# Modulated transformer block: attention plus gated convolution, then convolutional gated feed-forward

A Trainium2 kernel in Tile, and a series of changes to it. Each change is traced through the code, then its result is given.

The kernel walks 204 weight slots: 48 for `w_in`, 16 for `w_out`, and then four segments of `w_up` followed by `w_down`. Each weight tile arrives through the `raw` buffers in the order of `consume`, is split two slots ahead into F32R parts `hi` and `lo`, and feeds matmuls that sum three products (high by high and the two cross terms) into PSUM banks of 512 columns. Modulation vectors are built beside the slots by `Ada` objects, on the tensor engine or the vector engine, from `w_ada` tiles that share the same `raw` queue. Tasks registered with `at` run at given slots for norms, attention heads, convolutions, gates and bank evacuation, ordered inside a slot by the classes in `cls`. Most intermediates live in 43 `t2k` slots, which become free at a tile's last access, and tracked reads and writes order the engines.

## The inputs

The reference program's inputs, by name, type and shape:

~~~text
x: float32 [1, 256, 2048]
c: float32 [1, 2048]
w_ada: float32 [1, 2048, 12288]
b_ada: float32 [1, 12288]
norm1_g: float32 [1, 2048]
w_in: float32 [1, 2048, 6144]
q_norm_g: float32 [1, 128]
k_norm_g: float32 [1, 128]
conv_w: float32 [1, 3, 1024]
conv_b: float32 [1, 1024]
attn_out_g: float32 [1, 1024]
conv_out_g: float32 [1, 1024]
w_out: float32 [1, 2048, 2048]
norm2_g: float32 [1, 2048]
w_ffn_up: float32 [1, 2048, 11264]
ffn_conv_w: float32 [1, 3, 11264]
ffn_conv_b: float32 [1, 11264]
w_ffn_down: float32 [1, 5632, 2048]
~~~

## The kernel

This version passes the check below.

~~~python
from contextlib import ExitStack
import concourse.bass as bass
import concourse.tile as tile
from concourse import mybir
from concourse.masks import make_identity
from concourse._compat import with_exitstack
F32 = mybir.dt.float32
F32R = mybir.dt.float32r
AF = mybir.ActivationFunctionType
ALU = mybir.AluOpType
AX = mybir.AxisListType
P = 128
D = 2048
S = 256
NK = D // P
ATT = 1024
HD = 128
NH = 8
DFF = 5632
EPS = 1e-6
SCALE = HD ** -0.5
NEG = -1e30
SH1, SC1, G1, SH2, SC2, G2 = range(6)
CFG = {'ada': [[3, 12, 512, False, 51, 12], [3, 0, 512, True, 58, 2], [2, 0, 1024, False, 24, 17],
         [0, 4, 512, True, 5, 6], [2, 8, 1024, False, 28, 20], [1, 8, 1024, False, 7, 15], [4, 4, 512, True, 38, 9],
         [5, 0, 1024, False, 86, 25], [4, 8, 512, False, 46, 13], [0, 2, 256, False, 0, 7], [1, 2, 256, True, 0, 6],
         [4, 0, 512, True, 49, 1], [1, 4, 512, False, 2, 6], [0, 8, 512, True, 11, 8], [3, 4, 512, True, 36, 8],
         [0, 12, 512, False, 15, 9], [4, 12, 512, False, 60, 10], [5, 8, 1024, False, 107, 10]],
 'bufs': [43, 10, 5, 3, 2],
 'turns': [['k', 0, 2], ['c', 0, 2], ['g', 0, 2], ['x', 0, 2], ['v', 0, 2], ['q', 0, 2], ['v', 2, 4], ['x', 2, 4],
           ['k', 2, 4], ['q', 2, 4], ['c', 2, 4], ['g', 2, 4], ['g0', 4, 8], ['x0', 4, 8], ['k0', 4, 8],
           ['v1', 4, 8], ['x1', 4, 8], ['g1', 4, 8], ['q1', 4, 8], ['c1', 4, 8], ['q0', 4, 8], ['v0', 4, 8],
           ['k1', 4, 8], ['c0', 4, 8], ['k0', 8, 16], ['q0', 8, 16], ['q1', 8, 16], ['v0', 8, 16], ['k1', 8, 16],
           ['c0', 8, 16], ['v1', 8, 16], ['x0', 8, 16], ['g0', 8, 16], ['c1', 8, 16], ['x1', 8, 16],
           ['g1', 8, 16]],
 'fill': [[3, 8]],
 'fill_at': [0, 3, 1],
 'tr3': 1,
 'split': [4, 8],
 'segs': [8, 5, 5, 4],
 'heads': [1, 4, 4, 2, 0, 4, 3, 0],
 'head_steps': [1, 1, 2, 3, 4],
 'conv': [[1, 2, 2, 5, 4, 6, 7, 8], [2, 3, 3, 3, 2, 3, 2, 6]],
 'qk': [[2, 6], [0, 7]],
 'norms': [50, 55],
 'x1': 54,
 'fcols': 3,
 'hold': [3, 2, 0],
 'evac': [4, 0, 0],
 'sq': [4, 6, 0],
 'tr': [5, 6, 1],
 'part': 0,
 'up': [[1, 3], [1, 3], [0, 0], [2, 2]],
 'gate': [-21, -14, -2, -11],
 'cls': {'add': 2,
         'h2_rest': 0,
         'att_n': 1,
         'qk_norm': 0,
         'out_norm': 0,
         'cols': -1,
         'conv_q': 1,
         'att_q': 0,
         'up_gate': 2,
         'hold_a': 0,
         'spread': 2,
         'conv_m': 2,
         'ffn_cols': 2,
         'h_chunks': -1,
         'evac_a': -1,
         'evac_down': 1,
         'conv_p': -1,
         'up_conv': 2,
         'att_p': 2,
         'ss_part': 2,
         'up_sum': 0,
         'sq_out': 1,
         'att_s': -1,
         'tr_out': 1,
         'evac': 1,
         'qk_stat': 0,
         'load_x': 0,
         'att_t': 1,
         'att_o': 2,
         'gate_down': 2,
         'conv_g': 0,
         'conv_c': 2,
         'evac_in': 0,
         'qk_root': 0,
         'evac_out': 1},
 'la': 2,
 'h_act': True,
 'h_lag': 1,
 'hi_late': [2, 3, 4, 5, 6, 7, 8, 10, 12, 15, 18, 19, 27, 31, 42, 44, 49, 50, 52, 53, 54, 56, 57, 63, 67, 70, 71,
             75, 76, 78, 80, 82, 86, 89, 90, 92, 93, 95, 96, 98, 100, 107, 108, 109, 110, 113, 115, 117, 118, 119,
             120, 123, 126, 128, 129, 130, 133, 135, 136, 137, 138, 140, 143, 146, 147, 148, 154, 155, 158, 159,
             162, 164, 166, 167, 171, 172, 174, 175, 176, 177, 178, 179, 180, 182, 184, 185, 189, 190, 194, 196]}
@with_exitstack
def tile_block(
    ctx: ExitStack,
    tc: tile.TileContext,
    x, c, w_ada, b_ada, norm1_g, w_in, q_norm_g, k_norm_g, conv_w, conv_b,
    attn_out_g, conv_out_g, w_out, norm2_g, w_up, fcw, fcb, w_down, out,
):
    nc = tc.nc
    mm = nc.tensor.matmul
    act = nc.scalar.activation
    V = nc.vector
    const = ctx.enter_context(tc.tile_pool(name="const", bufs=1))
    sb = ctx.enter_context(tc.tile_pool(name="sb", bufs=1))
    ps = ctx.enter_context(tc.tile_pool(name="ps", bufs=1, space=bass.MemoryType.PSUM))
    ctx.enter_context(tc.manual_schedule())
    def bank(name):
        return ps.tile([P, 512], F32, tag="b", bufs=8, name=name)
    def t2k(name, dt=F32):
        return sb.tile([P, 512], dt, tag="t2k", bufs=N_T2K, name=name)
    def t1k(name, dt=F32):
        return sb.tile([P, 256], dt, tag="t1k", bufs=N_T1K, name=name)
    def small(n, name):
        return sb.tile([P, n], F32, tag="small", bufs=16, name=name, padded_shape=[P, 32])
    def t4k(name):
        return sb.tile([P, 1024], F32, tag="t4k", bufs=N_T4K, name=name)
    N_T2K, N_T1K, N_RAW, N_HL, N_T4K = CFG["bufs"]
    def rows(name, srcs):
        n = sum(r for _, r in srcs)
        t = const.tile([n, P], F32, name=name)
        at = 0
        for src, r in srcs:
            nc.scalar.dma_start(t[at:at + r, :], src)
            at += r
        return t, n
    def by_p(v):
        return v.rearrange("(r p) -> r p", p=P)
    vc, _ = rows("vc", [(by_p(c[0]), 16)])
    vb, nb = rows("vb", [(by_p(norm1_g[0]), 16), (by_p(b_ada[0]), 96)])
    ident = const.tile([P, P], F32, name="ident")
    make_identity(nc, ident)
    ones = const.tile([P, P], F32, name="ones")
    nc.vector.memset(ones, 1.0)
    c32 = const.tile([P, P], F32, name="c32")
    nc.vector.memset(c32, 1.0 / 32.0)
    mask = const.tile([P, 384], F32, name="mask")
    nc.gpsimd.memset(mask, 0.0)
    for a in (0, 256):
        nc.gpsimd.affine_select(out=mask[:, a:a + 128], in_=mask[:, a:a + 128],
                                compare_op=ALU.is_ge, fill=NEG, base=0,
                                pattern=[[-1, 128]], channel_multiplier=1)
    def to_cols(v, n, name):
        p = bank("pv_" + name)
        nc.tensor.transpose(p[:, :n], v[:n, :], ident[:n, :n])
        t = const.tile([P, n], F32, name=name)
        V.tensor_copy(t, p[:, :n])
        return t
    def rsqrt_a(ss, n, scale):
        m, t = small(n, "rsm"), small(n, "rst")
        V.tensor_scalar(m, ss, scale, EPS, op0=ALU.mult, op1=ALU.add)
        act(t, m, AF.Sqrt)
        return m, t
    def rsqrt_b(r, m, t):
        V.reciprocal(out=r, in_=t)
        V.scalar_tensor_tensor(out=t, in0=r, scalar=-0.5, in1=r, op0=ALU.mult, op1=ALU.mult)
        V.tensor_tensor(out=t, in0=t, in1=m, op=ALU.mult)
        V.scalar_tensor_tensor(out=r, in0=t, scalar=1.5, in1=r, op0=ALU.add, op1=ALU.mult)
    def rsqrt(r, ss, n, scale):
        rsqrt_b(r, *rsqrt_a(ss, n, scale))
    pending, ready = [], []
    def want(issue):
        pending.append(issue)
    def load_next():
        if pending:
            t = sb.tile([P, 4, 512], F32, tag="raw", bufs=N_RAW, name="raw")
            pending.pop(0)(t)
            ready.append(t)
    def take():
        t = ready.pop(0)
        return t
    def w_load(w, k0, nk, cols):
        def issue(t):
            if len(cols) == 1:
                a, n = cols[0]
                nc.sync.dma_start(
                    t[:, :nk, :n], w[0, k0 * P:(k0 + nk) * P, a:a + n].rearrange("(k p) f -> p k f", p=P))
            else:
                at = 0
                for a, n in cols:
                    nc.sync.dma_start(
                        t[:, :nk, at:at + n],
                        w[0, k0 * P:(k0 + nk) * P, a:a + n].rearrange("(k p) f -> p k f", p=P))
                    at += n
        return issue
    splits, halfway = [], []
    def split_hi(nk):
        t = take()
        hi = sb.tile([P, 4, 512], F32R, tag="hi", bufs=N_HL, name="hi")
        act(hi[:, :nk], t[:, :nk], AF.Copy)
        halfway.append((t, hi, nk))
    def split_lo():
        t, hi, nk = halfway.pop(0)
        lo = sb.tile([P, 4, 512], F32R, tag="lo", bufs=N_HL, name="lo")
        V.tensor_tensor(out=lo[:, :nk], in0=t[:, :nk], in1=hi[:, :nk].bitcast(F32), op=ALU.subtract)
        splits.append((hi, lo))
        load_next()
    csil = const.tile([P, NK], F32, name="csil")
    crep = const.tile([P, NK, 32], F32, name="crep")
    A1 = const.tile([P, NK], F32, name="A1")
    B1 = const.tile([P, NK], F32, name="B1")
    A2 = const.tile([P, NK], F32, name="A2")
    B2 = const.tile([P, NK], F32, name="B2")
    class Ada:
        def __init__(self, part, c0, n, pe):
            self.part, self.c0, self.n, self.pe = part, c0, n, pe
            self.rows = 2048 // n
            self.tiles = NK // self.rows
            self.nch = n // P
            self.acc = None
        def want(self, r):
            a = self.part * D + self.c0 * P
            k0 = r * self.rows
            def issue(t):
                nc.sync.dma_start(self.view(t), w_ada[0, k0 * P:(k0 + self.rows) * P, a:a + self.n]
                                  .rearrange("(k p) f -> p k f", p=P))
            return issue
        def view(self, t):
            return t.rearrange("p a b -> p (a b)").rearrange("p (k f) -> p k f", f=self.n)
        def consume(self, r):
            t = self.view(take())
            if r == self.tiles - 1 and self.gate():
                a = self.part * D + self.c0 * P
                self.bias = []
                for i in range(0, self.n, 512):
                    b = t2k(f"gb{self.part}_{self.c0}")
                    nc.sync.dma_start(b[0:1, :], b_ada[0:1, a + i:a + i + 512])
                    self.bias.append(b)
            if r == 0:
                what = f"ada{self.part}_{self.c0}"
                self.acc = (bank(what) if self.pe else t4k(what) if self.n > 512 else t2k(what))[:, :self.n]
            for j in range(self.rows):
                i = self.rows * r + j
                if self.pe:
                    q = 32 * (j % 4)
                    mm(self.acc[q:q + 32, :], crep[:, i, :], t[:, j, :],
                       start=(r == 0 and j < 4), stop=(r == self.tiles - 1 and j >= self.rows - 4),
                       tile_position=(0, q))
                elif i == 0:
                    V.tensor_scalar(self.acc, t[:, j, :], csil[:, i:i + 1], None, op0=ALU.mult)
                else:
                    V.scalar_tensor_tensor(out=self.acc, in0=t[:, j, :], scalar=csil[:, i:i + 1],
                                           in1=self.acc, op0=ALU.mult, op1=ALU.add)
            load_next()
        def gate(self):
            return self.part in (G1, G2)
        def evac(self):
            if self.pe:
                ev = t2k(f"adae{self.part}_{self.c0}")[:, :self.n]
                act(ev, self.acc, AF.Copy)
                self.acc = ev
            if self.gate():
                for i, b in enumerate(self.bias):
                    a = self.acc[0:1, i * 512:(i + 1) * 512]
                    V.scalar_tensor_tensor(out=a, in0=b[0:1, :], scalar=32.0 if self.pe else 1.0, in1=a,
                                           op0=ALU.mult, op1=ALU.add)
        def cols(self):
            m = self.nch
            z = small(8, "adaz")[:, :m]
            for h in range(0, m, 4):
                n = min(4, m - h)
                p = bank(f"adac{self.part}_{self.c0}")
                for k in range(n):
                    nc.tensor.transpose(p[:, k * P:(k + 1) * P], self.acc[:, (h + k) * P:(h + k + 1) * P], ident)
                if self.pe:
                    V.tensor_reduce(out=z[:, h:h + n],
                                    in_=p[:, :n * P].rearrange("p (k j r) -> p k j r", j=4, r=32)[:, :, :, 0],
                                    axis=AX.X, op=ALU.add)
                else:
                    for k in range(n):
                        act(self.acc[:, (h + k) * P:(h + k + 1) * P], p[:, k * P:(k + 1) * P], AF.Copy,
                            accum_out=z[:, h + k:h + k + 1])
            done.update((self.part, self.c0 + k) for k in range(m))
            b = bcol[:, self.part * NK + self.c0:self.part * NK + self.c0 + m]
            s = slice(self.c0, self.c0 + m)
            if self.part in (SH1, SH2):
                V.tensor_tensor(out=(B1 if self.part == SH1 else B2)[:, s], in0=z, in1=b, op=ALU.add)
            else:
                A, g = (A1, g1n) if self.part == SC1 else (A2, gain["n2"])
                V.scalar_tensor_tensor(out=z, in0=z, scalar=1.0, in1=b, op0=ALU.add, op1=ALU.add)
                V.tensor_tensor(out=A[:, s], in0=z, in1=g[:, s], op=ALU.mult)
        def spread(self):
            for i in range(0, self.n, 512):
                p = bank(f"adab{self.part}_{self.c0}")
                a = self.acc[:, i:i + 512]
                mm(p, c32 if self.pe else ones, a, start=True, stop=True)
                act(a, p, AF.Copy)
                gB[self.part, self.c0 // 4 + i // 512] = a
    gB = {}
    slots, tasks, extra = [], {}, {}
    def at(i, f, *a):
        tasks.setdefault(i, []).append((CFG["cls"].get(f.__name__, 0), f, a))
    done = set()
    now = [0]
    hT = {}
    pacc = {}
    mainp = {}
    QK = ["q0", "k0", "v0", "q1", "k1", "v1"]
    CV = ["c0", "x0", "g0", "c1", "x1", "g1"]
    COL = {"q0": 0, "q1": 1, "k0": 2, "k1": 3, "v0": 4, "v1": 5, "g0": 6, "g1": 7, "c0": 8, "c1": 9,
           "x0": 10, "x1": 11}
    def halves(v):
        return v[:, :256], v[:, 256:]
    def mm_tok(key, hi, lo, kts, nk, first, last, by_t=False):
        if first:
            mainp[key] = [bank(f"m{key}{t}") for t in range(2)]
        order = [(k, t) for t in range(2) for k in range(nk)] if by_t else [(k, t) for k in range(nk) for t in range(2)]
        for k, t in order:
            o = mainp[key][t]
            a, b = (v[:, t * P:(t + 1) * P] for v in kts[k])
            mm(o, a, hi[:, k], start=(first and k == 0), stop=False)
            mm(o, a, lo[:, k], start=False, stop=False)
            mm(o, b, hi[:, k], start=False, stop=(last and k == nk - 1))
    def evac_in(f):
        if in_last.get(f) == now[0]:
            done.add(f)
        for t in range(2):
            p = mainp[f][t]
            if (f, t) not in pacc:
                pacc[f, t] = t2k(f"pa_{f}{t}")
                act(pacc[f, t], p, AF.Copy)
            else:
                V.tensor_tensor(out=pacc[f, t], in0=p, in1=pacc[f, t], op=ALU.add)
    in_last = {}
    def pair_load(k, f):
        def issue(t):
            nc.sync.dma_start(t.rearrange("p (k h) f -> p k (h f)", k=2),
                              w_in[0, k * P:(k + 2) * P, COL[f] * 512:COL[f] * 512 + 1024]
                              .rearrange("(k p) f -> p k f", p=P))
        return issue
    turns, upto = [], {}
    for f, ka, kb in CFG["turns"]:
        fs, step = ((f,), 4) if f in COL else ((f + "0", f + "1"), 2)
        for g in fs:
            assert upto.get(g, 0) == ka
            upto[g] = kb
        turns += [(fs, k) for k in range(ka, kb, step)]
    assert len(upto) == 12 and set(upto.values()) == {16}
    uses = {}
    for i, (fs, _) in enumerate(turns):
        for f in fs:
            uses.setdefault(f, []).append(i)
    for i, (fs, k) in enumerate(turns):
        def near(f, d):
            u = uses[f]
            n = u.index(i) + d
            return 0 <= n < len(u) and abs(u[n] - i) <= 2
        def go(hi, lo, fs=fs, k=k, new=[not near(f, -1) for f in fs], end=[not near(f, 1) for f in fs]):
            m = 4 // len(fs)
            for h, f in enumerate(fs):
                mm_tok(f, hi[:, h::len(fs)], lo[:, h::len(fs)], [halves(hT[k + j]) for j in range(m)], m, new[h], end[h])
        slots.append((pair_load(k, fs[0]) if len(fs) == 2 else w_load(w_in, k, 4, [(COL[fs[0]] * 512, 512)]), 4, go))
        for f in fs:
            if not near(f, 1):
                at(len(slots), evac_in, f)
            if i == uses[f][-1]:
                in_last[f] = len(slots)
    N_IN = len(slots)
    mixT = {}
    x1, x1T = {}, {}
    ss2 = const.tile([P, 4, 2], F32, name="ss2")
    rAC = {}
    def load_x():
        for t in range(2):
            for f in range(4):
                x1[t, f] = t2k(f"x1_{t}{f}")
                nc.sync.dma_start(x1[t, f], x[0, t * P:(t + 1) * P, f * 512:(f + 1) * 512])
    def evac_a(f):
        done.add("ea")
        for t in range(2):
            y = t2k(f"y{f}{t}")
            V.scalar_tensor_tensor(out=y, in0=mainp["A", f][t], scalar=rAC["A"][:, t:t + 1], in1=gB[G1, f],
                                   op0=ALU.mult, op1=ALU.mult)
            V.tensor_tensor(out=x1[t, f], in0=y, in1=x1[t, f], op=ALU.add)
    def evac_c(f):
        assert "ea" in done and "part" in done
        done.add(f"ev{f}")
        for t in range(2):
            y = t2k(f"z{f}{t}")
            V.scalar_tensor_tensor(out=y, in0=mainp["C", f][t], scalar=rAC["C"][:, t:t + 1], in1=gB[G1, f],
                                   op0=ALU.mult, op1=ALU.mult)
            V.tensor_tensor(out=x1[t, f], in0=y, in1=x1[t, f], op=ALU.add)
    ya = {}
    def hold_a(f):
        assert ("A", f) in done
        for t in range(2):
            ya[t, f] = t2k(f"y{f}{t}")
            act(ya[t, f], mainp["A", f][t], AF.Copy, scale=rAC["A"][:, t:t + 1])
    def evac_out(f):
        assert ("C", f) in done
        done.add(f"ev{f}")
        for t in range(2):
            y = ya[t, f]
            V.scalar_tensor_tensor(out=y, in0=mainp["C", f][t], scalar=rAC["C"][:, t:t + 1], in1=y,
                                   op0=ALU.mult, op1=ALU.add)
            V.tensor_tensor(out=y, in0=y, in1=gB[G1, f], op=ALU.mult)
            V.tensor_tensor(out=x1[t, f], in0=y, in1=x1[t, f], op=ALU.add)
    def sq_out(f):
        assert f"ev{f}" in done
        done.add(f"sq{f}")
        for t in range(2):
            act(t2k("x1s"), x1[t, f], AF.Square, accum_out=ss2[:, f, t:t + 1])
    def tr_out(f):
        assert f"ev{f}" in done
        done.add(f"tr{f}")
        for h in range(2):
            p = bank(f"x1t{f}{h}")
            for k in range(2):
                for t in range(2):
                    nc.tensor.transpose(p[:, k * 256 + t * P:k * 256 + (t + 1) * P],
                                        x1[t, f][:, (2 * h + k) * P:(2 * h + k + 1) * P], ident)
            x1T[f * 2 + h] = t2k(f"x1T{f}{h}")
            act(x1T[f * 2 + h], p, AF.Copy)
    def ss_part():
        assert {"sq0", "sq1", "sq2"} <= done
        done.add("part")
        V.tensor_reduce(out=ss2[:, 3], in_=ss2[:, :3].rearrange("p f t -> p t f"), axis=AX.X, op=ALU.add)
        V.tensor_scalar(ss2[:, 3], ss2[:, 3], 1.0 / D, EPS, op0=ALU.mult, op1=ALU.add)
        act(small(2, "pre"), ss2[:, 3], AF.Sqrt)
    seq = [(g, part, k) for part, k0 in (("A", 0), ("C", 8)) for k in (k0, k0 + 4) for g in (0, 1)]
    seq += [(g, part, k) for g in (2, 3) for part, k0 in (("A", 0), ("C", 8)) for k in (k0, k0 + 4)]
    for n, (f, part, k) in enumerate(seq):
        def go(hi, lo, part=part, f=f, k=k, tf=n == len(seq) - 1):
            mm_tok((part, f), hi, lo, [halves(mixT[k + j]) for j in range(4)], 4, k % 8 == 0, k % 8 == 4, tf)
            if k % 8 == 4:
                done.add((part, f))
        slots.append((w_load(w_out, k, 4, [(f * 512, 512)]), 4, go))
        i = len(slots)
        if f < 3 and k == 4:
            at(i + CFG["hold"][f], hold_a, f)
        elif f < 3 and k == 12:
            at(i + CFG["evac"][f], evac_out, f)
            at(i + CFG["sq"][f], sq_out, f)
            at(i + CFG["tr"][f], tr_out, f)
        elif f == 3 and k == 4:
            at(i, evac_a, f)
            at(i + CFG["part"], ss_part)
    N_OUT = len(slots)
    h2T, gT, zp = {}, {}, {}
    def norm2():
        assert {"tr0", "tr1", "ev3"} <= done
        m, q, r = small(2, "n2m"), small(2, "n2q"), small(2, "n2r")
        for g, i in fill_a:
            g.consume(i)
        for t in range(2):
            act(t2k("x1s"), x1[t, 3], AF.Square, accum_out=q[:, t:t + 1])
        V.scalar_tensor_tensor(out=m, in0=q, scalar=1.0 / D, in1=ss2[:, 3], op0=ALU.mult, op1=ALU.add)
        act(q, m, AF.Sqrt)
        rsqrt_b(r, m, q)
        d = t1k("n2d")
        for t in range(2):
            V.tensor_scalar(d[:, t * P:(t + 1) * P], ident, r[:, t:t + 1], None, op0=ALU.mult)
        p = bank("n2b")
        mm(p[:, :256], ones, d, start=True, stop=True)
        for g, i in fill_b:
            g.consume(i)
        rB.append(t1k("rB"))
        act(rB[0], p[:, :256], AF.Copy)
        h2_chunks(range(cut[0]), p[:, :256])
    rB = []
    def h2_rest(ks):
        h2_chunks(ks, rB[0])
    def h2_chunks(ks, rB):
        assert all((part, c) in done for part in (SC2, SH2) for c in ks)
        ts = {}
        for n in range(len(ks) + 1):
            if n < len(ks):
                k = ks[n]
                xt = x1T[k // 2][:, (k % 2) * 256:(k % 2) * 256 + 256]
                t = ts[k] = t1k("h2f")
                V.scalar_tensor_tensor(out=t, in0=xt, scalar=A2[:, k:k + 1], in1=rB, op0=ALU.mult, op1=ALU.mult)
                h2T[k] = t2k(f"h2_{k}", F32R)
                act(h2T[k][:, :256], t, AF.Identity, bias=B2[:, k:k + 1])
            if n:
                k = ks[n - 1]
                V.scalar_tensor_tensor(out=h2T[k][:, 256:], in0=ts[k], scalar=B2[:, k:k + 1],
                                       in1=h2T[k][:, :256].bitcast(F32), op0=ALU.add, op1=ALU.subtract)
    at(N_OUT, evac_c, 3)
    at(N_OUT + CFG["tr3"], tr_out, 3)
    at(N_OUT, norm2)
    ub, uy = {}, {}
    def up_sum(grp):
        new = grp not in ub
        c = [t2k(f"ub{grp}") for _ in range(2)]
        for ft in range(4):
            act(c[ft // 2][:, (ft % 2) * 256:(ft % 2) * 256 + 256], zp[grp][ft][:, 256:], AF.Copy)
        for ft in range(4):
            d = c[ft // 2][:, (ft % 2) * 256:(ft % 2) * 256 + 256]
            V.tensor_tensor(out=d, in0=zp[grp][ft][:, :256], in1=d, op=ALU.add)
        if new:
            ub[grp] = c
        else:
            for a, b in zip(ub[grp], c):
                V.tensor_tensor(out=a, in0=a, in1=b, op=ALU.add)
        del zp[grp]
    def up_conv(grp):
        uy[grp] = [t2k(f"uy{grp}") for _ in range(2)]
        for w in range(2):
            for j in range(2):
                i = w * 44 + 2 * grp + j
                b, y = (v[w][:, j * 256:(j + 1) * 256] for v in (ub[grp], uy[grp]))
                act(y, b, AF.Identity, bias=fcols[3][:, i:i + 1], scale=fcols[2][:, i:i + 1])
        for w in range(2):
            for j in range(2):
                i = w * 44 + 2 * grp + j
                b, y = (v[w][:, j * 256:(j + 1) * 256] for v in (ub[grp], uy[grp]))
                V.scalar_tensor_tensor(out=y[:, 1:], in0=b[:, :255], scalar=fcols[1][:, i:i + 1], in1=y[:, 1:],
                                       op0=ALU.mult, op1=ALU.add)
                V.scalar_tensor_tensor(out=y[:, 2:], in0=b[:, :254], scalar=fcols[0][:, i:i + 1], in1=y[:, 2:],
                                       op0=ALU.mult, op1=ALU.add)
        del ub[grp]
        act(uy[grp][0], uy[grp][0], AF.Silu)
    def up_gate(grp):
        g, u = uy.pop(grp)
        V.tensor_tensor(out=g, in0=g, in1=u, op=ALU.mult)
        hi, lo = t2k(f"gh{grp}", F32R), t2k(f"gl{grp}", F32R)
        act(hi, g, AF.Copy)
        V.tensor_tensor(out=lo, in0=g, in1=hi.bitcast(F32), op=ALU.subtract)
        for j in range(2):
            gT[2 * grp + j] = (hi[:, j * 256:(j + 1) * 256], lo[:, j * 256:(j + 1) * 256])
    dacc = {}
    def evac_down(seg, f):
        assert seg < len(SEGS) - 1 or f"gd{f}" in done
        done.add(f"ed{seg}{f}")
        for t in range(2):
            p = mainp["D", seg, f][t]
            if seg == 0:
                dacc[t, f] = t2k(f"da{t}{f}")
                act(dacc[t, f], p, AF.Copy)
            elif seg < len(SEGS) - 1:
                V.tensor_tensor(out=dacc[t, f], in0=p, in1=dacc[t, f], op=ALU.add)
            else:
                y = t2k(f"d{f}{t}")
                V.tensor_tensor(out=y, in0=p, in1=gB[G2, f], op=ALU.mult)
                V.tensor_tensor(out=y, in0=y, in1=x1[t, f], op=ALU.add)
                nc.sync.dma_start(out[0, t * P:(t + 1) * P, f * 512:(f + 1) * 512], y)
    def gate_down(f):
        assert f"ed{len(SEGS) - 2}{f}" in done
        done.add(f"gd{f}")
        for t in range(2):
            V.tensor_tensor(out=dacc[t, f], in0=dacc[t, f], in1=gB[G2, f], op=ALU.mult)
            V.tensor_tensor(out=x1[t, f], in0=dacc[t, f], in1=x1[t, f], op=ALU.add)
    SEGS, a = [], 0
    for n in CFG["segs"]:
        SEGS.append((a, a + n))
        a += n
    NS, *cut = CFG["split"]
    for seg, (ga, gb_) in enumerate(SEGS):
        turns = [((0, 16), range(ga, gb_))]
        if seg == 0:
            turns = [(ks, range(NS)) for ks in zip([0] + cut, cut + [16])] + [((0, 16), range(NS, gb_))]
        for ks, grps in turns:
            for grp in grps:
                for k in range(ks[0], ks[1], 4):
                    def go(hi, lo, grp=grp, k=k, ks=ks):
                        if k == ks[0]:
                            zp[grp] = [bank(f"z{grp}_{ft}") for ft in range(4)]
                        order = [(j, ft) for j in range(4) for ft in range(4)]
                        begins, ends = k == ks[0], k + 4 == ks[1]
                        wide = [e + (1,) for e in order]
                        low = [e + (0,) for e in order]
                        if begins and ends:
                            run = wide[:4] + low + wide[4:]
                        elif begins or not ends and k // 4 % 2 == 0:
                            run = wide + low
                        else:
                            run = low + wide
                        for j, ft, w in run:
                            if w:
                                mm(zp[grp][ft], hi[:, j, ft * P:(ft + 1) * P], h2T[k + j],
                                   start=begins and j == 0, stop=ends and j == 3)
                            else:
                                mm(zp[grp][ft][:, :256], lo[:, j, ft * P:(ft + 1) * P], h2T[k + j][:, :256],
                                   start=False, stop=False)
                    slots.append((w_load(w_up, k, 4, [(grp * 256, 256), (DFF + grp * 256, 256)]), 4, go))
                at(len(slots), up_sum, grp)
                if ks[1] == 16:
                    at(len(slots) + CFG["up"][seg][0], up_conv, grp)
                    at(len(slots) + CFG["up"][seg][1], up_gate, grp)
        ka, kb = 2 * ga, 2 * gb_
        if seg == len(SEGS) - 1:
            for f in range(4):
                at(len(slots) + CFG["gate"][f], gate_down, f)
        if seg == 1:
            UP_3 = len(slots)
        cuts = {18: (4, 4, 4, 3, 3), 16: (4, 4, 4, 4), 14: (4, 4, 3, 3), 12: (4, 4, 4), 10: (4, 3, 3), 8: (3, 3, 2), 6: (2, 2, 2)}[kb - ka]
        parts = []
        for f in range(0, 4, 2):
            k = ka
            for n in cuts:
                parts += [(f, k, n), (f + 1, k, n)]
                k += n
        for f, k, n in parts:
            def go(hi, lo, seg=seg, f=f, k=k, n=n, ka=ka, kb=kb):
                last = k + n == kb
                mm_tok(("D", seg, f), hi, lo, [gT[k + j] for j in range(n)], n, k == ka, last,
                       last and seg == len(SEGS) - 1)
            slots.append((w_load(w_down, k, n, [(f * 512, 512)]), n, go))
            if k + n == kb:
                at(len(slots), evac_down, seg, f)
    ready_at = {}
    def spread_loads(g, a, span):
        for r in range(g.tiles):
            s = a + r * span // g.tiles
            extra.setdefault(s, []).append((g, r))
        at(s + 1, g.evac)
        at(s + 2, g.spread if g.gate() else g.cols)
        ready_at.update({(g.part, g.c0 + k): s + 2 for k in range(g.nch)})
    ada_init = [Ada(SC1, 0, 256, True), Ada(SH1, 0, 256, True)]
    def h_chunks(ks):
        assert all((part, k) in done for k in ks for part in (SC1, SH1))
        ts = {}
        for n in range(len(ks) + 1):
            if n < len(ks):
                k = ks[n]
                xt = xnT[k // 2][:, (k % 2) * 256:(k % 2) * 256 + 256]
                t = ts[k] = t1k("hf")
                if CFG["h_act"]:
                    act(t, xt, AF.Identity, scale=A1[:, k:k + 1], bias=B1[:, k:k + 1])
                else:
                    V.tensor_scalar(t, xt, A1[:, k:k + 1], B1[:, k:k + 1], op0=ALU.mult, op1=ALU.add)
                hT[k] = t2k(f"h{k}", F32R)
                act(hT[k][:, :256], t, AF.Copy)
            if n:
                k = ks[n - 1]
                V.tensor_tensor(out=hT[k][:, 256:], in0=ts[k], in1=hT[k][:, :256].bitcast(F32), op=ALU.subtract)
    fill = []
    for part, c0 in CFG["fill"]:
        g = Ada(part, c0, 512, True)
        fill += [(g, r) for r in range(g.tiles)]
    n0, n1, n2 = CFG["fill_at"]
    extra.setdefault(N_OUT - 1, []).extend(fill[:n0])
    fill_a, fill_b = fill[n0:n0 + n1], fill[n0 + n1:n0 + n1 + n2]
    for i, (g, r) in enumerate(fill):
        if i >= n0 + n1 + n2:
            extra.setdefault(N_OUT + (i - n0 - n1 - n2) // 2, []).append((g, r))
        if r == g.tiles - 1:
            a = N_OUT + 1 + max(0, (i - n0 - n1 - n2) // 2)
            at(a, g.evac)
            at(a + 1, g.cols)
            ready_at.update({(g.part, g.c0 + k): a + 1 for k in range(4)})
    for part, c0, n, pe, a, span in CFG["ada"]:
        spread_loads(Ada(part, c0, n, pe), a, span)
    by_slot = {}
    for k in range(2, NK):
        by_slot.setdefault(max(ready_at[SC1, k], ready_at[SH1, k]) + CFG["h_lag"], []).append(k)
    for i, ks in by_slot.items():
        at(i, h_chunks, ks)
    for k in range(cut[0], NK, 4):
        at(max(N_OUT + 1, *(ready_at[part, k + j] + 1 for part in (SC2, SH2) for j in range(4))),
           h2_rest, range(k, k + 4))
    ssq = const.tile([P, 32], F32, name="ssq")
    rqk = const.tile([P, 32], F32, name="rqk")
    ssA = const.tile([P, 2], F32, name="ssA")
    def col(which, t, h):
        return (h // 4) * 16 + (0 if which == "q" else 8) + t * 4 + h % 4
    def qk_stat(f):
        which, half = f[0], int(f[1])
        done.add(f + "s")
        assert f in done
        for t in range(2):
            y = t2k("sqj")
            for j in range(4):
                i = col(which, t, 4 * half + j)
                act(y[:, j * P:(j + 1) * P], pacc[f, t][:, j * P:(j + 1) * P], AF.Square,
                    accum_out=ssq[:, i:i + 1])
    def qk_rs(half):
        return ssq[:, 16 * half:16 * half + 16], rqk[:, 16 * half:16 * half + 16]
    rs = {}
    def qk_root(half):
        assert f"q{half}s" in done and f"k{half}s" in done
        rs[half] = rsqrt_a(qk_rs(half)[0], 16, 1.0 / HD)
    def qk_norm(half):
        rsqrt_b(qk_rs(half)[1], *rs[half])
        done.add(f"qk{half}")
        i = col("q", 0, 4 * half)
        V.tensor_scalar(rqk[:, i:i + 8], rqk[:, i:i + 8], SCALE, None, op0=ALU.mult)
        for t in range(2):
            i = col("k", t, 4 * half)
            p3 = pacc[f"k{half}", t].rearrange("p (h d) -> p h d", d=HD)
            V.tensor_tensor(out=p3, in0=p3, in1=rqk[:, i:i + 4].unsqueeze(2).to_broadcast([P, 4, HD]),
                            op=ALU.mult)
    att = {}
    ssC = const.tile([P, 2], F32, name="ssC")
    def att_t(h):
        assert f"qk{h // 4}" in done
        p = bank(f"at{h}")
        for i, w in enumerate("qk"):
            for t in range(2):
                nc.tensor.transpose(p[:, i * 256 + t * P:i * 256 + (t + 1) * P],
                                    pacc[f"{w}{h // 4}", t][:, (h % 4) * P:(h % 4 + 1) * P], ident)
        qT, kT = t1k("qT"), t1k("kT")
        act(qT, p[:, :256], AF.Copy, scale=gain["q"])
        act(kT, p[:, 256:], AF.Copy, scale=gain["k"])
        att[h] = [qT, kT]
    def att_s(h):
        qT, kT = att[h]
        p = bank(f"as{h}")
        mm(p[:, :128], qT[:, :128], kT[:, :128], start=True, stop=True)
        mm(p[:, 128:384], qT[:, 128:], kT, start=True, stop=True)
        s = t2k("s")[:, :384]
        V.tensor_tensor(out=s, in0=p[:, :384], in1=mask, op=ALU.add)
        m, z = small(2, "m"), small(2, "z")
        V.reduce_max(out=m[:, 0:1], in_=s[:, :128], axis=AX.X)
        V.reduce_max(out=m[:, 1:2], in_=s[:, 128:], axis=AX.X)
        i, j = (col("q", t, h) for t in range(2))
        V.scalar_tensor_tensor(out=m, in0=m, scalar=-1.0, in1=rqk[:, i:j + 1:j - i], op0=ALU.mult, op1=ALU.mult)
        act(s[:, :128], s[:, :128], AF.Exp, bias=m[:, 0:1], scale=rqk[:, i:i + 1], accum_out=z[:, 0:1])
        act(s[:, 128:], s[:, 128:], AF.Exp, bias=m[:, 1:2], scale=rqk[:, j:j + 1], accum_out=z[:, 1:2])
        att[h] = s, z
    def att_n(h):
        s, z = att[h]
        r = small(2, "r")
        V.reciprocal(out=r, in_=z)
        act(s[:, :128], s[:, :128], AF.Copy, scale=r[:, 0:1])
        act(s[:, 128:], s[:, 128:], AF.Copy, scale=r[:, 1:2])
        att[h] = s
    def att_p(h):
        s = att[h]
        p = bank(f"ap{h}")
        for j in range(3):
            nc.tensor.transpose(p[:, j * P:(j + 1) * P], s[:, j * P:(j + 1) * P], ident)
        pt = t2k("pt")[:, :384]
        act(pt, p[:, :384], AF.Copy)
        att[h] = pt
    def mix_tile(k, src, gcol):
        mixT[k] = t2k(f"mix{k}", F32R)
        q, y = t1k("sq"), t1k("my")
        act(y, src, AF.Copy, scale=gcol)
        act(mixT[k][:, :256], y, AF.Copy)
        act(q, src, AF.Square)
        V.tensor_tensor(out=mixT[k][:, 256:], in0=y, in1=mixT[k][:, :256].bitcast(F32), op=ALU.subtract)
        return q
    def att_o(h):
        assert f"v{h // 4}" in done
        pt = att[h]
        p = bank(f"ao{h}")
        v = [pacc[f"v{h // 4}", t][:, (h % 4) * P:(h % 4 + 1) * P] for t in range(2)]
        mm(p[:, :256], v[0], pt[:, :256], start=True, stop=False)
        mm(p[:, 128:256], v[1], pt[:, 256:], start=False, stop=True)
        att[h] = (p, mix_tile(h, p[:, :256], gain["A"][:, h:h + 1]))
    sums = {}
    def add_square(w, q, first, last):
        if first:
            sums[w] = q
            return
        V.tensor_tensor(out=sums[w], in0=sums[w], in1=q, op=ALU.add)
        if last:
            p = bank("ss" + w)
            for t in range(2):
                mm(p[:, t:t + 1], sums[w][:, t * P:(t + 1) * P], ones[:, 0:1], start=True, stop=True)
            V.tensor_copy(ssA if w == "A" else ssC, p[:, :2])
    def att_q(h):
        _, q = att.pop(h)
        done.add(f"ss{h}")
        add_square("A", q, len([1 for g in range(8) if f"ss{g}" in done]) == 1,
                   all(f"ss{g}" in done for g in range(8)))
    def out_norm(w, s):
        assert all(f"ss{h}" in done for h in range(8)) if w == "A" else {"cq0", "cq1"} <= done
        r = const.tile([P, 2], F32, name="r" + w)
        rsqrt(r, s, 2, 1.0 / ATT)
        rAC[w] = r
    for half in range(2):
        for w in "qk":
            at(in_last[f"{w}{half}"], qk_stat, f"{w}{half}")
        i = max(in_last[f"{w}{half}"] for w in "qk")
        at(i + CFG["qk"][half][0], qk_root, half)
        at(i + CFG["qk"][half][1], qk_norm, half)
        n = i + CFG["qk"][half][1]
        for j in range(4):
            h = 4 * half + j
            for i, f in zip([0] + CFG["head_steps"], (att_t, att_s, att_n, att_p, att_o, att_q)):
                at(n + CFG["heads"][h] + i, f, h)
    at(CFG["norms"][0], out_norm, "A", ssA)
    cv, cq = {}, {}
    def conv_p(half):
        assert f"c{half}" in done and f"x{half}" in done
        done.add(f"p{half}")
        for t in range(2):
            a, b = pacc[f"c{half}", t], pacc[f"x{half}", t]
            V.tensor_tensor(out=a, in0=a, in1=b, op=ALU.mult)
    def tr_tok(f, h):
        p = bank(f"tr{f}{h}")
        for k in range(2):
            for t in range(2):
                nc.tensor.transpose(p[:, k * 256 + t * P:k * 256 + (t + 1) * P],
                                    pacc[f, t][:, (2 * h + k) * P:(2 * h + k + 1) * P], ident)
        return p
    def conv_c(half, h):
        assert f"p{half}" in done
        p = t2k("cp")
        act(p, tr_tok(f"c{half}", h), AF.Copy)
        for k in range(2):
            i = 4 * half + 2 * h + k
            s = p[:, k * 256:(k + 1) * 256]
            y = t1k("cv")
            act(y, s, AF.Identity, bias=gain["cb"][:, i:i + 1], scale=gain["cw"][2][:, i:i + 1])
            V.scalar_tensor_tensor(out=y[:, 1:], in0=s[:, :255], scalar=gain["cw"][1][:, i:i + 1], in1=y[:, 1:],
                                   op0=ALU.mult, op1=ALU.add)
            V.scalar_tensor_tensor(out=y[:, 2:], in0=s[:, :254], scalar=gain["cw"][0][:, i:i + 1], in1=y[:, 2:],
                                   op0=ALU.mult, op1=ALU.add)
            cv[i] = y
    def conv_g(half, h):
        assert f"g{half}" in done
        done.add(f"gm{half}{h}")
        p = tr_tok(f"g{half}", h)
        for k in range(2):
            y = cv[4 * half + 2 * h + k]
            V.tensor_tensor(out=y, in0=p[:, k * 256:(k + 1) * 256], in1=y, op=ALU.mult)
    def conv_m(half, h):
        assert f"gm{half}{h}" in done
        for k in range(2):
            i = 4 * half + 2 * h + k
            cq[i] = mix_tile(8 + i, cv.pop(i), gain["C"][:, i:i + 1])
    def conv_q(half):
        done.add(f"cq{half}")
        for j in range(4):
            add_square("C", cq.pop(4 * half + j), half == 0 and j == 0, half == 1 and j == 3)
    for half in range(2):
        xl, gl = max(in_last[f"x{half}"], in_last[f"c{half}"]), in_last[f"g{half}"]
        o = CFG["conv"][half]
        at(xl + o[0], conv_p, half)
        at(xl + o[1], conv_c, half, 0)
        at(xl + o[2], conv_c, half, 1)
        at(gl + o[3], conv_g, half, 0)
        at(gl + o[4], conv_g, half, 1)
        at(gl + o[5], conv_m, half, 0)
        at(gl + o[6], conv_m, half, 1)
        at(gl + o[7], conv_q, half)
    at(CFG["norms"][1], out_norm, "C", ssC)
    at(CFG["x1"], load_x)
    LA = CFG["la"]
    consume = []
    steps = [("a", g, r) for g in ada_init for r in range(g.tiles)]
    consume += steps[:2] + [("w", 0)] + steps[2:] + [("w", 1)]
    for i in range(len(slots)):
        if i == N_OUT:
            consume += [("a", g, r) for g, r in fill_a + fill_b]
        if i + LA < len(slots):
            consume.append(("w", i + LA))
        consume += [("a", g, r) for g, r in extra.get(i, [])]
    for e in consume:
        want(slots[e[1]][0] if e[0] == "w" else e[1].want(e[2]))
    xr = []
    for t in range(2):
        r = sb.tile([P, 4, 512], F32, tag="hi", bufs=N_HL, name="xr").rearrange("p a b -> p (a b)")
        nc.sync.dma_start(r, x[0, t * P:(t + 1) * P, :])
        xr.append(r)
    for _ in range(N_RAW):
        load_next()
    ccol = to_cols(vc, 16, "ccol")
    act(csil, ccol, AF.Silu)
    V.tensor_copy(crep, csil.unsqueeze(2).to_broadcast([P, NK, 32]))
    s2 = small(2, "n1t")
    junk = sb.tile([P, 4, 512], F32, tag="lo", bufs=N_HL, name="j1").rearrange("p a b -> p (a b)")
    for t in range(2):
        act(junk, xr[t], AF.Square, accum_out=s2[:, t:t + 1])
    r1 = small(2, "n1r")
    rsqrt(r1, s2, 2, 1.0 / D)
    for a, b in ((0, 256), (256, 1024), (1024, 2048)):
        for t in range(2):
            V.tensor_scalar(xr[t][:, a:b], xr[t][:, a:b], r1[:, t:t + 1], None, op0=ALU.mult)
    for _, g, r in steps[:2]:
        g.consume(r)
    vbc = to_cols(vb, nb, "vbc")
    g1n, bcol = vbc[:, 0:16], vbc[:, 16:112]
    xnT = {}
    def xn_cols(js):
        for j in js:
            p = bank(f"xn{j}")
            for k in range(2):
                for t in range(2):
                    nc.tensor.transpose(p[:, k * 256 + t * P:k * 256 + (t + 1) * P],
                                        xr[t][:, (2 * j + k) * P:(2 * j + k + 1) * P], ident)
            xnT[j] = t2k(f"xnT{j}")
            act(xnT[j], p, AF.Copy)
    xn_cols([0])
    ada_init[0].evac()
    ada_init[0].cols()
    split_hi(slots[0][1])
    split_lo()
    xn_cols([1, 2])
    ada_init[1].consume(0)
    xn_cols([3, 4, 5])
    ada_init[1].consume(1)
    ada_init[1].evac()
    ada_init[1].cols()
    h_chunks(range(2))
    xn_cols([6, 7])
    split_hi(slots[1][1])
    split_lo()
    v1, n1 = rows("v1", [(by_p(norm2_g[0]), 16), (conv_w[0].rearrange("k (r p) -> (k r) p", p=P), 24),
                         (by_p(conv_b[0]), 8), (by_p(attn_out_g[0]), 8), (by_p(conv_out_g[0]), 8),
                         (q_norm_g, 1), (k_norm_g, 1)])
    vf = [rows(f"vf{k}", [(by_p(src), 88)])[0] for k, src in
          enumerate((fcw[0, 0], fcw[0, 1], fcw[0, 2], fcb[0]))]
    fcols, gain = [], {}
    def ffn_cols():
        v1c = to_cols(v1, n1, "v1c")
        gain.update(n2=v1c[:, 0:16], cw=[v1c[:, 16 + 8 * k:24 + 8 * k] for k in range(3)], cb=v1c[:, 40:48],
                    A=v1c[:, 48:56], C=v1c[:, 56:64], q=v1c[:, 64:65], k=v1c[:, 65:66])
        for k, v in enumerate(vf):
            fcols.append(to_cols(v, 88, f"fc{k}"))
    at(CFG["fcols"], ffn_cols)
    for i in range(len(slots)):
        more = i + LA < len(slots)
        hi_late = i == N_OUT or i in CFG["hi_late"]
        if more and not hi_late:
            split_hi(slots[i + LA][1])
        now[0] = i
        todo = sorted(tasks.pop(i, []), key=lambda e: e[0])
        for c, f, a in todo:
            if c < 2:
                f(*a)
        if more and hi_late:
            split_hi(slots[i + LA][1])
        if more:
            split_lo()
        for c, f, a in todo:
            if c == 2:
                f(*a)
        hi, lo = splits.pop(0)
        slots[i][2](hi, lo)
        for g, r in extra.get(i, []):
            g.consume(r)
    for i in sorted(tasks):
        for _, f, a in sorted(tasks[i], key=lambda e: e[0]):
            f(*a)
_INS = ['x', 'c', 'w_ada', 'b_ada', 'norm1_g', 'w_in', 'q_norm_g', 'k_norm_g', 'conv_w', 'conv_b',
        'attn_out_g', 'conv_out_g', 'w_out', 'norm2_g', 'w_ffn_up', 'ffn_conv_w', 'ffn_conv_b',
        'w_ffn_down']
_OUTS = [((1, 256, 2048), 'float32')]
def kernel(**inputs):
    import numpy as _np
    import concourse.bacc as _bacc
    import concourse.tile as _tile
    from concourse import mybir as _mybir
    from concourse.bass_utils import run_bass_kernel_spmd as _run
    nc = _bacc.Bacc("TRN2", target_bir_lowering=False, num_devices=1)
    arrays, args = {}, []
    for name in _INS:
        a = _np.ascontiguousarray(inputs[name])
        arrays[f"in_{name}_dram"] = a
        args.append(nc.dram_tensor(f"in_{name}_dram", a.shape, _mybir.dt.from_np(a.dtype), kind="ExternalInput").ap())
    for i, (shape, dtype) in enumerate(_OUTS):
        dt = _mybir.dt.from_np(_np.dtype(dtype))
        args.append(nc.dram_tensor(f"out_{i}_dram", shape, dt, kind="ExternalOutput").ap())
    with _tile.TileContext(nc) as tc:
        tile_block(tc, *args)
    r = _run(nc, [arrays], core_ids=[0])
    got = tuple(r.results[0][f"out_{i}_dram"] for i in range(len(_OUTS)))
    return got[0]
~~~

## The check

Each version is built for the chip and then run in the instruction-level simulator with its race detector on. The run must end, and the outputs must be finite and agree with the reference within bounds. A version can fail by a data race (a PSUM bank conflict among them), a semaphore race, a deadlock, NaN or inf, wrong values, a read of memory that it has not written, or a refusal by the build. The simulator fills memory that was never written with NaN and refuses most reads of bytes that still belong to an earlier tile. Tile gives a tile its slot at its first write; tiles of one tag take their slots in the order in which the code first writes them, while other ready work may be reordered; a deadlock over slots is found when the kernel is built.

## Change 1, to the kernel above

This one passes the check and is taken as given; a later change starts from it.

~~~diff
--- before.py
+++ after.py
@@ -305,16 +305,19 @@
            "x0": 10, "x1": 11}
     def halves(v):
         return v[:, :256], v[:, 256:]
-    def mm_tok(key, hi, lo, kts, nk, first, last, by_t=False):
+    def mm_tok(key, hi, lo, kts, nk, first, last, by_t=False, halved=False):
         if first:
             mainp[key] = [bank(f"m{key}{t}") for t in range(2)]
-        order = [(k, t) for t in range(2) for k in range(nk)] if by_t else [(k, t) for k in range(nk) for t in range(2)]
-        for k, t in order:
-            o = mainp[key][t]
+        whole = slice(0, 512)
+        order = [(k, t, whole) for t in range(2) for k in range(nk)] if by_t else [(k, t, whole) for k in range(nk) for t in range(2)]
+        if halved:
+            order = order[:nk] + [(k, 1, slice(h, h + 256)) for h in (0, 256) for k in range(nk)]
+        for k, t, s in order:
+            o = mainp[key][t][:, s]
             a, b = (v[:, t * P:(t + 1) * P] for v in kts[k])
-            mm(o, a, hi[:, k], start=(first and k == 0), stop=False)
-            mm(o, a, lo[:, k], start=False, stop=False)
-            mm(o, b, hi[:, k], start=False, stop=(last and k == nk - 1))
+            mm(o, a, hi[:, k, s], start=(first and k == 0), stop=False)
+            mm(o, a, lo[:, k, s], start=False, stop=False)
+            mm(o, b, hi[:, k, s], start=False, stop=(last and k == nk - 1 and s.stop == 512))
     def evac_in(f):
         if in_last.get(f) == now[0]:
             done.add(f)
~~~

## Change 2, on top of change 1

~~~diff
--- before.py
+++ after.py
@@ -28,13 +28,13 @@
          [0, 12, 512, False, 15, 9], [4, 12, 512, False, 60, 10], [5, 8, 1024, False, 107, 10]],
  'bufs': [43, 10, 5, 3, 2],
  'turns': [['k', 0, 2], ['c', 0, 2], ['g', 0, 2], ['x', 0, 2], ['v', 0, 2], ['q', 0, 2], ['v', 2, 4], ['x', 2, 4],
-           ['k', 2, 4], ['q', 2, 4], ['c', 2, 4], ['g', 2, 4], ['g0', 4, 8], ['x0', 4, 8], ['k0', 4, 8],
+           ['k', 2, 4], ['c', 2, 4], ['g', 2, 4], ['q', 2, 4], ['g0', 4, 8], ['x0', 4, 8], ['k0', 4, 8],
            ['v1', 4, 8], ['x1', 4, 8], ['g1', 4, 8], ['q1', 4, 8], ['c1', 4, 8], ['q0', 4, 8], ['v0', 4, 8],
            ['k1', 4, 8], ['c0', 4, 8], ['k0', 8, 16], ['q0', 8, 16], ['q1', 8, 16], ['v0', 8, 16], ['k1', 8, 16],
-           ['c0', 8, 16], ['v1', 8, 16], ['x0', 8, 16], ['g0', 8, 16], ['c1', 8, 16], ['x1', 8, 16],
+           ['c0', 8, 12], ['c0', 12, 16], ['v1', 8, 16], ['x0', 8, 16], ['g0', 8, 16], ['c1', 8, 16], ['x1', 8, 16],
            ['g1', 8, 16]],
  'fill': [[3, 8]],
- 'fill_at': [0, 3, 1],
+ 'fill_at': [0, 3, 2],
  'tr3': 1,
  'split': [4, 8],
  'segs': [8, 5, 5, 4],
@@ -43,15 +43,18 @@
  'conv': [[1, 2, 2, 5, 4, 6, 7, 8], [2, 3, 3, 3, 2, 3, 2, 6]],
  'qk': [[2, 6], [0, 7]],
  'norms': [50, 55],
- 'x1': 54,
- 'fcols': 3,
- 'hold': [3, 2, 0],
+ 'x1': 52,
+ 'fcols': 5,
+ 'vload': 23,
+ 'spr': [0, 1],
+ 'slag': [2, 7],
+ 'hold': [3, 1, 0],
  'evac': [4, 0, 0],
  'sq': [4, 6, 0],
  'tr': [5, 6, 1],
  'part': 0,
  'up': [[1, 3], [1, 3], [0, 0], [2, 2]],
- 'gate': [-21, -14, -2, -11],
+ 'gate': [-20, -14, -2, -11],
  'cls': {'add': 2,
          'h2_rest': 0,
          'att_n': 1,
@@ -90,9 +93,9 @@
  'la': 2,
  'h_act': True,
  'h_lag': 1,
- 'hi_late': [2, 3, 4, 5, 6, 7, 8, 10, 12, 15, 18, 19, 27, 31, 42, 44, 49, 50, 52, 53, 54, 56, 57, 63, 67, 70, 71,
-             75, 76, 78, 80, 82, 86, 89, 90, 92, 93, 95, 96, 98, 100, 107, 108, 109, 110, 113, 115, 117, 118, 119,
-             120, 123, 126, 128, 129, 130, 133, 135, 136, 137, 138, 140, 143, 146, 147, 148, 154, 155, 158, 159,
+ 'hi_late': [2, 3, 4, 5, 6, 7, 8, 10, 12, 15, 18, 19, 27, 31, 42, 44, 49, 50, 52, 53, 54, 57, 63, 67, 70, 71, 75,
+             76, 78, 80, 82, 86, 89, 90, 92, 93, 95, 96, 98, 100, 107, 108, 109, 110, 113, 115, 117, 118, 119, 120,
+             123, 126, 128, 129, 130, 133, 135, 136, 137, 138, 140, 143, 146, 147, 148, 153, 154, 155, 158, 159,
              162, 164, 166, 167, 171, 172, 174, 175, 176, 177, 178, 179, 180, 182, 184, 185, 189, 190, 194, 196]}
 @with_exitstack
 def tile_block(
@@ -120,12 +123,12 @@
     def t4k(name):
         return sb.tile([P, 1024], F32, tag="t4k", bufs=N_T4K, name=name)
     N_T2K, N_T1K, N_RAW, N_HL, N_T4K = CFG["bufs"]
-    def rows(name, srcs):
+    def rows(name, srcs, queue=nc.scalar):
         n = sum(r for _, r in srcs)
         t = const.tile([n, P], F32, name=name)
         at = 0
         for src, r in srcs:
-            nc.scalar.dma_start(t[at:at + r, :], src)
+            queue.dma_start(t[at:at + r, :], src)
             at += r
         return t, n
     def by_p(v):
@@ -136,6 +139,8 @@
     make_identity(nc, ident)
     ones = const.tile([P, P], F32, name="ones")
     nc.vector.memset(ones, 1.0)
+    onesr = const.tile([P, P], F32R, name="onesr")
+    V.tensor_copy(onesr, ones)
     c32 = const.tile([P, P], F32, name="c32")
     nc.vector.memset(c32, 1.0 / 32.0)
     mask = const.tile([P, 384], F32, name="mask")
@@ -212,6 +217,7 @@
             self.tiles = NK // self.rows
             self.nch = n // P
             self.acc = None
+            self.two = []
         def want(self, r):
             a = self.part * D + self.c0 * P
             k0 = r * self.rows
@@ -258,6 +264,13 @@
                     a = self.acc[0:1, i * 512:(i + 1) * 512]
                     V.scalar_tensor_tensor(out=a, in0=b[0:1, :], scalar=32.0 if self.pe else 1.0, in1=a,
                                            op0=ALU.mult, op1=ALU.add)
+                if CFG["spr"][self.part == G2] and not self.pe:
+                    for i in range(0, self.n, 512):
+                        a = self.acc[:, i:i + 512]
+                        hi, lo = t2k("adah", F32R), t2k("adal", F32R)
+                        act(hi, a, AF.Copy)
+                        V.tensor_tensor(out=lo, in0=a, in1=hi.bitcast(F32), op=ALU.subtract)
+                        self.two.append((hi, lo))
         def cols(self):
             m = self.nch
             z = small(8, "adaz")[:, :m]
@@ -287,7 +300,12 @@
             for i in range(0, self.n, 512):
                 p = bank(f"adab{self.part}_{self.c0}")
                 a = self.acc[:, i:i + 512]
-                mm(p, c32 if self.pe else ones, a, start=True, stop=True)
+                if self.two:
+                    hi, lo = self.two.pop(0)
+                    mm(p, onesr, hi, start=True, stop=False)
+                    mm(p, onesr, lo, start=False, stop=True)
+                else:
+                    mm(p, c32 if self.pe else ones, a, start=True, stop=True)
                 act(a, p, AF.Copy)
                 gB[self.part, self.c0 // 4 + i // 512] = a
     gB = {}
@@ -538,9 +556,12 @@
                 V.tensor_tensor(out=dacc[t, f], in0=p, in1=dacc[t, f], op=ALU.add)
             else:
                 y = t2k(f"d{f}{t}")
-                V.tensor_tensor(out=y, in0=p, in1=gB[G2, f], op=ALU.mult)
-                V.tensor_tensor(out=y, in0=y, in1=x1[t, f], op=ALU.add)
-                nc.sync.dma_start(out[0, t * P:(t + 1) * P, f * 512:(f + 1) * 512], y)
+                w = 256 if f == 3 and t == 1 else 512
+                for h in range(0, 512, w):
+                    s = slice(h, h + w)
+                    V.tensor_tensor(out=y[:, s], in0=p[:, s], in1=gB[G2, f][:, s], op=ALU.mult)
+                    V.tensor_tensor(out=y[:, s], in0=y[:, s], in1=x1[t, f][:, s], op=ALU.add)
+                    nc.sync.dma_start(out[0, t * P:(t + 1) * P, f * 512 + h:f * 512 + h + w], y[:, s])
     def gate_down(f):
         assert f"ed{len(SEGS) - 2}{f}" in done
         done.add(f"gd{f}")
@@ -601,7 +622,7 @@
             def go(hi, lo, seg=seg, f=f, k=k, n=n, ka=ka, kb=kb):
                 last = k + n == kb
                 mm_tok(("D", seg, f), hi, lo, [gT[k + j] for j in range(n)], n, k == ka, last,
-                       last and seg == len(SEGS) - 1)
+                       last and seg == len(SEGS) - 1, last and seg == len(SEGS) - 1 and f == 3)
             slots.append((w_load(w_down, k, n, [(f * 512, 512)]), n, go))
             if k + n == kb:
                 at(len(slots), evac_down, seg, f)
~~~

The schedule in `CFG` is retuned, `spread` for G2 uses a two-part F32R split against `onesr`, and the last output tile is computed and stored in halves. Two things are to be checked: whether the `t2k` slots suffice for `adah` and `adal` from `evac` until `spread`, and whether each half of the last `mainp` bank holds its complete sum when `evac_down` reads it.

The G2 entries `[5, 0, 1024, False, 86, 25]` and `[5, 8, 1024, False, 107, 10]` have eight tiles each. Their last tiles fall in slots 107 and 115, `evac` in 108 and 116, `spread` in 109 and 117. Each `evac` writes two `adah` and two `adal`. At 108 `t2k` also holds 16 `h2T`, 8 `x1`, 4 `dacc`, 8 tiles of `gT` for groups 4 to 7, and 2 `gb`: 42 of 43. At 116 it holds 16 + 8 + 8, two `ub`, two `gb` and the four: 40. At 52, where `load_x` now runs, it holds 16 `mixT`, 8 `x1` and two modulation sums. The slots suffice.

The halved call is the last part of `f == 3`, with `n` 2 and `k` at `ka + 6`, so `first` is false and `start` clears nothing. Token tile 1 adds three products for both `k` to columns 0 to 255, then to 256 to 511, over the earlier sums. Only the second half carries `stop`; the Trainium skill's PSUM page says that flag has no observable effect. `evac_down` is issued after slot 203 and reads the bank behind all these writes, so both halves are complete.

Verdict: it passes the check.

Result: the version passed the check.

## Change 3, to the kernel above

~~~diff
--- before.py
+++ after.py
@@ -836,7 +836,7 @@
     LA = CFG["la"]
     consume = []
     steps = [("a", g, r) for g in ada_init for r in range(g.tiles)]
-    consume += steps[:2] + [("w", 0)] + steps[2:] + [("w", 1)]
+    consume += steps + [("w", 0), ("w", 1)]
     for i in range(len(slots)):
         if i == N_OUT:
             consume += [("a", g, r) for g, r in fill_a + fill_b]
@@ -869,6 +869,21 @@
     vbc = to_cols(vb, nb, "vbc")
     g1n, bcol = vbc[:, 0:16], vbc[:, 16:112]
     xnT = {}
+    def split_first():
+        t = take()
+        hi, lo = (sb.tile([P, 4, 512], F32R, tag=g, bufs=N_HL, name=g) for g in ("hi", "lo"))
+        for k in range(2):
+            s = slice(2 * k, 2 * k + 2)
+            h = t1k("hf")
+            V.tensor_scalar(h, xnT[0][:, k * 256:(k + 1) * 256], A1[:, k:k + 1], B1[:, k:k + 1],
+                            op0=ALU.mult, op1=ALU.add)
+            hT[k] = t2k(f"h{k}", F32R)
+            act(hT[k][:, :256], h, AF.Copy)
+            act(hi[:, s], t[:, s], AF.Copy)
+            V.tensor_tensor(out=hT[k][:, 256:], in0=h, in1=hT[k][:, :256].bitcast(F32), op=ALU.subtract)
+            V.tensor_tensor(out=lo[:, s], in0=t[:, s], in1=hi[:, s].bitcast(F32), op=ALU.subtract)
+        splits.append((hi, lo))
+        load_next()
     def xn_cols(js):
         for j in js:
             p = bank(f"xn{j}")
~~~

The initial load order in `consume` now places all `ada_init` tiles before the first two weight tiles, and a function `split_first` is added. Two things are to be checked: whether `hT[0]`, `hT[1]` and slot 0's `hi` and `lo` are each produced once before slot 0 reads them, and whether each `take()` in the prologue receives the `raw` tile loaded for its caller.

`h_chunks(range(2))` writes `hT[0]` and `hT[1]`, and the prologue's `split_hi(slots[0][1])` with `split_lo()` writes slot 0's `hi` and `lo`. `split_first` is called nowhere, so each is produced once, ahead of slot 0, and their order holds; what they contain depends on `take()`.

`pending` and `ready` are both popped from the front, so tiles come in the order of `consume`. That is now SC1 0, SC1 1, SH1 0, SH1 1, slot 0, slot 1. The prologue takes two for SC1, and its third take is `split_hi(slots[0][1])`, which gets SH1's first `w_ada` tile. `ada_init[1].consume(0)` gets SH1's second tile and multiplies it by `crep` chunks 0 to 7 in place of 8 to 15. `ada_init[1].consume(1)` gets slot 0's `w_in` tile. From the sixth take on, the one for slot 1, the tiles match again.

Slot 0 therefore projects `k0` and `k1` with modulation weights, and `B1[:, 0:2]` shifts `hT[0]` and `hT[1]` by meaningless sums. Each of these six loads fills all 2048 columns of its tile, so the numbers stay finite but wrong, and slots 0 to 5 carry them into all six projections.

Verdict: it gives wrong values.

Result: the version gave wrong values.

~~~text
output 0 (1, 256, 2048): relative error 8.183e-01 (under 2e-2 is asked for); farthest at (0, 101, 1275): -83.59358978271484 for 86.86952209472656
~~~

## Change 4, on top of change 2

~~~diff
--- before.py
+++ after.py
@@ -128,7 +128,7 @@
         t = const.tile([n, P], F32, name=name)
         at = 0
         for src, r in srcs:
-            queue.dma_start(t[at:at + r, :], src)
+            nc.scalar.dma_start(t[at:at + r, :], src)
             at += r
         return t, n
     def by_p(v):
@@ -632,7 +632,7 @@
             s = a + r * span // g.tiles
             extra.setdefault(s, []).append((g, r))
         at(s + 1, g.evac)
-        at(s + 2, g.spread if g.gate() else g.cols)
+        at(s + (CFG["slag"][g.part == G2] if g.gate() else 2), g.spread if g.gate() else g.cols)
         ready_at.update({(g.part, g.c0 + k): s + 2 for k in range(g.nch)})
     ada_init = [Ada(SC1, 0, 256, True), Ada(SH1, 0, 256, True)]
     def h_chunks(ks):
@@ -917,19 +917,22 @@
     xn_cols([6, 7])
     split_hi(slots[1][1])
     split_lo()
-    v1, n1 = rows("v1", [(by_p(norm2_g[0]), 16), (conv_w[0].rearrange("k (r p) -> (k r) p", p=P), 24),
-                         (by_p(conv_b[0]), 8), (by_p(attn_out_g[0]), 8), (by_p(conv_out_g[0]), 8),
-                         (q_norm_g, 1), (k_norm_g, 1)])
-    vf = [rows(f"vf{k}", [(by_p(src), 88)])[0] for k, src in
-          enumerate((fcw[0, 0], fcw[0, 1], fcw[0, 2], fcb[0]))]
+    vecs = []
+    def load_v():
+        vecs.append(rows("v1", [(by_p(norm2_g[0]), 16), (conv_w[0].rearrange("k (r p) -> (k r) p", p=P), 24),
+                                (by_p(conv_b[0]), 8), (by_p(attn_out_g[0]), 8), (by_p(conv_out_g[0]), 8),
+                                (q_norm_g, 1), (k_norm_g, 1)], nc.sync)[0])
+        for k, src in enumerate((fcw[0, 0], fcw[0, 1], fcw[0, 2], fcb[0])):
+            vecs.append(rows(f"vf{k}", [(by_p(src), 88)], nc.sync)[0])
     fcols, gain = [], {}
     def ffn_cols():
-        v1c = to_cols(v1, n1, "v1c")
+        v1c = to_cols(vecs[0], 66, "v1c")
         gain.update(n2=v1c[:, 0:16], cw=[v1c[:, 16 + 8 * k:24 + 8 * k] for k in range(3)], cb=v1c[:, 40:48],
                     A=v1c[:, 48:56], C=v1c[:, 56:64], q=v1c[:, 64:65], k=v1c[:, 65:66])
-        for k, v in enumerate(vf):
+        for k, v in enumerate(vecs[1:]):
             fcols.append(to_cols(v, 88, f"fc{k}"))
-    at(CFG["fcols"], ffn_cols)
+    at(CFG["vload"], load_v)
+    at(CFG["vload"] + CFG["fcols"], ffn_cols)
     for i in range(len(slots)):
         more = i + LA < len(slots)
         hi_late = i == N_OUT or i in CFG["hi_late"]
~~~

The small-vector loads become a task `load_v` at slot 23 followed by `ffn_cols`, with `rows` issuing on `nc.scalar` whatever its `queue` argument, and G2's `spread` is delayed. Two things are to be checked: whether the `vecs` tiles are fully loaded before `to_cols` transposes them and `gain` is first read, and whether the `t2k` slots suffice while `adah` and `adal` await `spread`.

`rows` ignores `queue`, so `load_v` at slot 23 issues seven DMAs on `nc.scalar` into disjoint rows of `v1`, 66 in all, and one of 88 rows for each of `vf0` to `vf3`. `ffn_cols` at 28 transposes `v[:n, :]` with `n` 66 and 88, exactly the rows written. These transposes depend on the DMAs' writes, and the Trainium skill's DMA page says that a completion semaphore at its full increment means the data has landed, so the issuing queue decides nothing. `gain` is first read by `att_t(0)` at 28 + 6 + 1 = 35, behind the copies of `to_cols`.

G2's last tiles are consumed in slots 107 and 115, `evac` runs at 108 and 116, and `slag` sets `spread` at 114 and 122. At 108 the tag holds 16 `h2T`, 8 `x1`, 4 `dacc`, 8 `gT`, 2 `gb` and 4 `adah` and `adal`, 42 tiles for 43 slots. The second four meet their fullest point at 121: 16 + 8 + 8 `dacc` + 2 `gT` + 2 `ub` + 2 `uy` + 4 = 42.

Verdict: it passes the check.

Result: the version passed the check.

## Change 5, on top of change 2

~~~diff
--- before.py
+++ after.py
@@ -330,12 +330,15 @@
         order = [(k, t, whole) for t in range(2) for k in range(nk)] if by_t else [(k, t, whole) for k in range(nk) for t in range(2)]
         if halved:
             order = order[:nk] + [(k, 1, slice(h, h + 256)) for h in (0, 256) for k in range(nk)]
-        for k, t, s in order:
+        for low, k, t, s in sorted(((low, *e) for low in (False, True) for e in order),
+                                   key=lambda e: (by_t * e[2], e[3].start * halved * e[2], e[0])):
             o = mainp[key][t][:, s]
             a, b = (v[:, t * P:(t + 1) * P] for v in kts[k])
-            mm(o, a, hi[:, k, s], start=(first and k == 0), stop=False)
-            mm(o, a, lo[:, k, s], start=False, stop=False)
-            mm(o, b, hi[:, k, s], start=False, stop=(last and k == nk - 1 and s.stop == 512))
+            if low:
+                mm(o, a, lo[:, k, s], start=False, stop=(last and k == nk - 1 and s.stop == 512))
+            else:
+                mm(o, a, hi[:, k, s], start=(first and k == 0), stop=False)
+                mm(o, b, hi[:, k, s], start=False, stop=False)
     def evac_in(f):
         if in_last.get(f) == now[0]:
             done.add(f)
@@ -632,7 +635,7 @@
             s = a + r * span // g.tiles
             extra.setdefault(s, []).append((g, r))
         at(s + 1, g.evac)
-        at(s + 2, g.spread if g.gate() else g.cols)
+        at(s + (CFG["slag"][g.part == G2] if g.gate() else 2), g.spread if g.gate() else g.cols)
         ready_at.update({(g.part, g.c0 + k): s + 2 for k in range(g.nch)})
     ada_init = [Ada(SC1, 0, 256, True), Ada(SH1, 0, 256, True)]
     def h_chunks(ks):
@@ -917,19 +920,22 @@
     xn_cols([6, 7])
     split_hi(slots[1][1])
     split_lo()
-    v1, n1 = rows("v1", [(by_p(norm2_g[0]), 16), (conv_w[0].rearrange("k (r p) -> (k r) p", p=P), 24),
-                         (by_p(conv_b[0]), 8), (by_p(attn_out_g[0]), 8), (by_p(conv_out_g[0]), 8),
-                         (q_norm_g, 1), (k_norm_g, 1)])
-    vf = [rows(f"vf{k}", [(by_p(src), 88)])[0] for k, src in
-          enumerate((fcw[0, 0], fcw[0, 1], fcw[0, 2], fcb[0]))]
+    vecs = []
+    def load_v():
+        vecs.append(rows("v1", [(by_p(norm2_g[0]), 16), (conv_w[0].rearrange("k (r p) -> (k r) p", p=P), 24),
+                                (by_p(conv_b[0]), 8), (by_p(attn_out_g[0]), 8), (by_p(conv_out_g[0]), 8),
+                                (q_norm_g, 1), (k_norm_g, 1)], nc.sync)[0])
+        for k, src in enumerate((fcw[0, 0], fcw[0, 1], fcw[0, 2], fcb[0])):
+            vecs.append(rows(f"vf{k}", [(by_p(src), 88)], nc.sync)[0])
     fcols, gain = [], {}
     def ffn_cols():
-        v1c = to_cols(v1, n1, "v1c")
+        v1c = to_cols(vecs[0], 66, "v1c")
         gain.update(n2=v1c[:, 0:16], cw=[v1c[:, 16 + 8 * k:24 + 8 * k] for k in range(3)], cb=v1c[:, 40:48],
                     A=v1c[:, 48:56], C=v1c[:, 56:64], q=v1c[:, 64:65], k=v1c[:, 65:66])
-        for k, v in enumerate(vf):
+        for k, v in enumerate(vecs[1:]):
             fcols.append(to_cols(v, 88, f"fc{k}"))
-    at(CFG["fcols"], ffn_cols)
+    at(CFG["vload"], load_v)
+    at(CFG["vload"] + CFG["fcols"], ffn_cols)
     for i in range(len(slots)):
         more = i + LA < len(slots)
         hi_late = i == N_OUT or i in CFG["hi_late"]
~~~

`mm_tok` now sorts its matmuls so those on `hi` precede those on `lo`, the small-vector loads move into `load_v`, and G2's `spread` is delayed. Two things are to be checked: whether the sorted order begins each bank's group with its `start` matmul and keeps every product exactly once, and whether `gain`, `fcols` and the `t2k` slots for `adah` and `adal` suit the later tasks.

The sort key is `(by_t * e[2], e[3].start * halved * e[2], e[0])`, and `sorted` is stable. With both flags false only `low` counts: all `hi` entries come in `order`, then all `lo` entries. `by_t` first separates the token tiles, and `halved` then separates the halves of tile 1. In each bank `mainp[key][t]` the first matmul is `k == 0` with `low` false, which carries `start` when `first` holds; the Trainium skill's PSUM page confines that clear to one bank. Each `(k, t, s)` appears once as `hi`, giving `a` and `b`, and once as `lo`, giving `a`: three products. In the halved call `first` is false, so its second half clears nothing.

`ffn_cols` runs at 23 + 5 = 28; `att_t(0)` reads `gain` at 35 and `up_conv(0)` reads `fcols` at 75. G2's four split tiles live from 108 to 114 and from 116 to 122. In those spans `t2k` peaks at 16 `h2T` + 8 `x1` + 4 `dacc` + 8 `gT` + 2 `gb` + 4 = 42 at 108, and at 16 + 8 + 8 + 2 `gT` + 2 `ub` + 2 `uy` + 4 = 42 at 121, below 43.

Verdict: it passes the check.

Result: the version passed the check.
